# A change to a kernel

A Trainium2 kernel in raw Bass. Each change is traced through the code before it is run; then its result is given, and at the end why.

## The inputs

From the reference program:

~~~python
D_MODEL = 2048
BATCH = 1
SEQ = 256
DEPTH = 1
GRID_W = 64
MIX_WIDTH = D_MODEL
CONV_WIDTH = MIX_WIDTH // 2
NA_HEADS = 16
NA_HEAD_DIM = (MIX_WIDTH - CONV_WIDTH) // NA_HEADS
NA_WIDTH = NA_HEADS * NA_HEAD_DIM
CONV_KERNEL = 31
WIN_ROWS_MAX = 8
WIN_COLS = 16
D_FF = 4 * D_MODEL
IN_COLS = 2 * CONV_WIDTH + 3 * NA_WIDTH
RMS_EPS = 1e-6
LN_EPS = 1e-5
NEG_INF = -1e30
H_A = 8
DQK_A = 128
DV_A = 256
D_A = H_A * DV_A
QK_A = H_A * DQK_A
CHUNK = 64
CONV_K = 4
H_B = 16
D_NOPE = 128
D_ROPE = 64
D_HQK = D_NOPE + D_ROPE
D_VB = 128
D_B = H_B * D_VB
Q_LORA = 512
KV_LORA = 512
Q_BLOCK = 128
ROPE_THETA = 10000.0
EPS = 1e-6
NEG_INF_2 = -1e30
SPLIT_SIZES = (QK_A, QK_A, D_A, D_A, H_A, H_A, D_A, Q_LORA, KV_LORA, D_ROPE, D_B, D_MODEL, D_MODEL)
N_IN = sum(SPLIT_SIZES)
_drawn_inputs = setup_inputs
def setup_inputs(seed=0):
    out = dict(first_inputs(seed))
    for name, value in second_inputs(seed + 1).items():
        if name != "x":
            out[name + "_2"] = value
    return out
def setup_inputs(seed=0):
    import zlib
    import numpy as np
    out = dict(_drawn_inputs(seed))
    spreads = {}
    factors = {'b_dw': 4.26,
     'conv_ln_b': 7.153,
     'rpb': 8.0,
     'norm_g_2': 8.0,
     'mlstm_norm_g_2': 8.0,
     'q_lat_g_2': 8.0,
     'kv_lat_g_2': 8.0,
     'q_norm_g_2': 8.0,
     'k_norm_g_2': 8.0}
    for name, (base, spread) in spreads.items():
        noise = np.random.default_rng([zlib.crc32(name.encode()), seed]).standard_normal(out[name].shape)
        drawn = base * np.exp(spread * noise) if base else spread * noise
        out[name] = __import__('jax').numpy.asarray(drawn.astype(out[name].dtype))
    for name, factor in factors.items():
        out[name] = (out[name] * factor).astype(out[name].dtype)
    return out
~~~

## The kernel

This version passes the check below. Parts that the changes do not touch are left out, as marked.

~~~python
from contextlib import ExitStack
from dataclasses import dataclass
import numpy as np
import concourse.bass as bass
from concourse import mybir
F32 = mybir.dt.float32
F32R = mybir.dt.float32r
I32 = mybir.dt.int32
ALU = mybir.AluOpType
ACT = mybir.ActivationFunctionType
AX = mybir.AxisListType
P = 128
# ... lines 13 to 42 left out
def stripes():
# ... lines 44 to 46 left out
    for n in range(2):
        add(f"gate{n}", "w_in", 2 + n, 16, "A", 0)
# ... lines 49 to 124 left out
        self.sem, self.base = (earlier.sem, earlier.base + base) if later else (earlier, base)
# ... lines 126 to 128 left out
    def wait_ge(self, sem, value):
        if isinstance(sem, Later):
            sem, value = sem.sem, sem.base + value
        if value > self.past.get(sem.name, 0):
            self.engine.wait_ge(sem, value)
            self.past[sem.name] = value
class Chain:
    def __init__(self, sem):
        self.sem, self.n = sem, 0
# ... lines 138 to 141 left out
def two_blocks(nc, d, out):
    with ExitStack() as ctx:
        def sb(name, shape, dt=F32):
            return ctx.enter_context(nc.sbuf_tensor(name, shape, dt))
        def sem(name):
            return ctx.enter_context(nc.semaphore(name))
# ... lines 148 to 179 left out
        by = {s.name: s for s in ST}
# ... lines 181 to 183 left out
        def E(name):
            return 2 * by[name].last + 1
# ... lines 186 to 189 left out
        X0 = ar(4096, 4096).rearrange("p (t n) -> p t n", t=2)
# ... lines 191 to 213 left out
        ROWS = [AR[0:8, 9260 + 256 * i:9516 + 256 * i] for i in range(9)]
        ML_E = [ar(15660 + 384 * i, 384) for i in range(2)]
        ML_S = [ar(16428 + 384 * i, 384) for i in range(2)]
        ROPE_T = [ar(18688 + 64 * i, 64).rearrange("p (t n) -> p t n", t=2) for i in range(3)]
        KTMP = ar(18432, 256).rearrange("p (a t n) -> p a t n", a=2, t=2)
        HQT = ar(4096, 2048).rearrange("p (c n) -> p c n", c=8)
        HKT = ar(6144, 2048).rearrange("p (c n) -> p c n", c=8)
        HQR = ar(8192, 1024).rearrange("p (c n) -> p c n", c=4)
        HKR = ar(9216, 2048).rearrange("p (c a n) -> p c a n", c=4, a=2)
        HV = ar(11264, 2048).rearrange("p (t n) -> p t n", t=2)
        ZB = [ar(13312 + 1024 * i, 1024).rearrange("p (t n) -> p t n", t=2) for i in range(2)]
        SG.append(ar(15360, 1024).rearrange("p (t n) -> p t n", t=2))
        at_p = [ar(16384 + 384 * i, 384) for i in range(3)]
        at_tb = [ar(17536 + 384 * i, 384) for i in range(3)]
        xd = d["x"].rearrange("(t p) n -> p t n", p=P)
        od = out.rearrange("(t p) n -> p t n", p=P)
        ss4_x, ss_x, mix_ss = stat(8), stat(2), stat(8)
        x1_ss, ss_x1, dn_ss, x2_ss, ss_x2 = stat(8), stat(2), stat(8), stat(8), stat(2)
        RS = {}
        for name, w in (("r0", 2), ("ln", 2), ("mix0", 1), ("mix1", 1), ("x1", 2), ("dn0", 1), ("dn1", 1), ("x2", 2),
                         ("lat0", 2), ("lat1", 2),
                        ("q0", 16), ("k00", 8), ("k01", 8), ("q1", 16), ("k10", 8), ("k11", 8)):
            RS[name] = (stat(w), stat(w))
        for h in range(8):
            RS[f"ml{h}"] = (stat(2), stat(2))
        r0h, r2h, ss_t = stat(2), stat(2), stat(2)
        ln6, lnmv = [stat(12), stat(12)], [stat(2), stat(2)]
        na_mx, na_sm, na_rc = ([stat(2) for _ in range(4)] for _ in range(3))
        gqk = stat(1)
        uN, eN, kss = stat(16), stat(16), stat(2)
        ml_dn, ml_ss, ml_t1, ml_sc = ([stat(2) for _ in range(2)] for _ in range(4))
        lat_ss = [stat(2) for _ in range(2)]
        ssq, ssr, ssk = ([stat(16).rearrange("p (t h) -> p t h", t=2) for _ in range(2)] for _ in range(3))
# ... lines 247 to 253 stand in the diff
        d_ys = [sem(f"d_ys{i}") for i in range(4)]
        d_gs = [sem(f"d_gs{i}") for i in range(4)]
        d_ly, d_lg = [sem(f"d_ly{i}") for i in range(2)], [sem(f"d_lg{i}") for i in range(2)]
        d_lx = [sem(f"d_lx{i}") for i in range(4)]
        d_out = sem("d_out")
        s_hi, s_lo, s_mm, half_mm = sem("w_hi"), sem("w_lo"), sem("mm_unit"), sem("half_mm")
        def sems(*names):
            return (sem(n) for n in names)
        X1, X2 = 8, 24
        x_t, u_t, qk_t, na_s, na_t, na_o, ya_t, ln_t, ln2_t = sems(
            "x_t", "u_t", "qk_t", "na_s", "na_t", "na_o", "ya_t", "ln_t", "ln2_t")
        up_t, sm_t, row_t, row_n, ml_s, ml_o, ml_t = sems(
            "up_t", "sm_t", "row_t", "row_n", "ml_s", "ml_o", "ml_t")
        act_own, x_h, x_sq, gate_t, a_c, u_c, cv0, qk_e, qk_c = sems(
            "act_own", "x_h", "x_sq", "gate_t", "a_c", "u_c", "cv0", "qk_e", "qk_c")
        v_e, na_e, na_tc, na_x, ya_h, ln_c, ln_z, ln_th, yc_h = sems(
            "v_e", "na_e", "na_tc", "na_x", "ya_h", "ln_c", "ln_z", "ln_th", "yc_h")
        mx_c, mx_q, up_z, up_h, dn_c, sin_out, qk2_e, qk2_p, qk2_th = sems(
            "mx_c", "mx_q", "up_z", "up_h", "dn_c", "sin_out", "qk2_e", "qk2_p", "qk2_th")
        sm_e, sm_c, row_l, row_x, k_sq, ml_e, ml_q, ml_h, lat_e = sems(
            "sm_e", "sm_c", "row_l", "row_x", "k_sq", "ml_e", "ml_q", "ml_h", "lat_e")
        lat_q, qr_e, uk_c, kr_c = sems(
            "lat_q", "qr_e", "uk_c", "kr_c")
        rs_in, r_half, dve_own, x_l, u_d, cv, upad, na_m, na_r = sems(
            "rs_in", "r_half", "dve_own", "x_l", "u_d", "cv", "upad", "na_m", "na_r")
        ya_l, ln_b, ln_n, ln_y, yc_l, mx_b, mx_a, x_a, up_s, up_l = sems(
            "ya_l", "ln_b", "ln_n", "ln_y", "yc_l", "mx_b", "mx_a", "x_a", "up_s", "up_l")
        dn_a, sin_in, rope, qk2_v, qk2_r, row_i, row_e, row_d, krope = sems(
            "dn_a", "sin_in", "rope", "qk2_v", "qk2_r", "row_i", "row_e", "row_d", "krope")
        v2one, oz_m, ml_a, ml_st, ml_x, ml_l, ya_y, hkr0, zb_c = sems(
            "v2one", "oz_m", "ml_a", "ml_st", "ml_x", "ml_l", "ya_y", "hkr0", "zb_c")
        uq_r, qr_v, qr_s, uk_s, q_sc, uk_m, kr_v, at_b, at_x = sems(
            "uq_r", "qr_v", "qr_s", "uk_s", "q_sc", "uk_m", "kr_v", "at_b", "at_x")
# ... lines 287 to 324 left out
        ORDER = ["r0", "ln", "mix0", "mix1", "x1", "dn0", "dn1", "x2", *(f"ml{h}" for h in range(8)), "lat0", "lat1", "q0", "k00", "k01",
# ... lines 326 to 359 left out
        for n in range(2):
            emptied[f"gate{n}"], emptied[f"a{n}"] = (gate_t, n + 1), (a_c, n + 1)
# ... lines 362 to 384 left out
        B1, B2 = by["up00"].first, by["qk20"].first
        TAIL, HEAD = (B1 - 4, B2 - 4, NU - 4), (B1, B2)
# ... lines 387 to 391 left out
        def slots_and_splits(late=0):
            at = {}
            for v in range(NU):
                slot = 2 * v - 9 if v < RING else done_slot(v - RING)
                at.setdefault(slot + late * (v - 3 in HEAD or v - 4 in HEAD), []).append(v)
            return [(slot, at.get(slot, [])) for slot in range(-9, total_slots)]
        LN = E("v1") + 2
        NA0 = [E("v0") - 4 + 6 * i for i in range(8)] + [E("v1") + (-4, 0, 12, 16, 20, 24, 28, 32)[i] for i in range(8)]
        YA0 = [NA0[7] + 8, NA0[15] + 8]
        LNS = [LN, LN, LN + 1, LN + 1, LN + 4, LN + 4, LN + 6, LN + 6]
# ... lines 402 to 412 left out
        use += [(LNS[k], "ln", k) for k in range(8)]
# ... lines 414 to 427 left out
        def pe(e):
# ... lines 429 to 471 left out
            def u_side():
                for n in range(2):
                    for pair in range(2):
                        yield E(f"a{n}") + 6 + pair
                        b = bank(TBK["u", 2 * n + pair], (u_c, 2 * n + pair + 1))
                        q.wait_ge(d_cst, 16)
# ... lines 478 to 522 left out
            def ln_side():
                for g in range(4):
                    yield LNS[g]
                    t, hf = g // 2, g % 2
                    b = bank(TBK["ln", g], (ln_b, g + 1))
# ... lines 528 to 531 left out
                for pair in range(4):
                    yield LNS[4 + pair]
                    b = bank(TBK["ln", 4 + pair], (ln_z, pair + 1))
# ... lines 535 to 694 left out
            sides = [Side(g) for g in (u_side(), qk_side(), na_side(), ya_side(), ln_side(), norm_side(B1, X1), up_side(),
# ... lines 696 to 718 left out
        def act(e):
# ... lines 720 to 723 left out
                if junk_at[0] is not None:
                    q.wait_ge(*junk_at[0])
                e.activation(junk[:, 0:src.shape[1]], src, ACT.Square, accum_out=into).then_inc(s.sem if isinstance(s, Later) else s, 1)
                junk_at[0] = (s, value)
            def copy_scaled(st, dst, r):
                for t in range(2):
                    ins = e.activation(dst[:, t], gps[st.pair][t][:, 0:dst.shape[2]], ACT.Copy, scale=r[:, t:t + 1])
                return ins
            def tanh_scaled(st, dst, r):
                for t in range(2):
                    ins = e.activation(dst[:, t], gps[st.pair][t][:, :], ACT.Tanh, scale=r[:, t:t + 1])
                return ins
            def two(b):
                return sps[b][:, :].rearrange("p (k n) -> p k n", k=2)
            def turn_hi(T, kt, b, scale=1.0):
                return e.activation(T[:, kt:kt + 2, :], two(b), ACT.Copy, scale=scale)
            def turn_hi_g(T, kt, b, name, i):
                for k in range(2):
                    ins = e.activation(T[:, kt + k, :], sps[b][:, k * 256:(k + 1) * 256], ACT.Copy, scale=vec(name, i + k))
                return ins
            def split(u):
                n = size(u)
                q.wait_ge(d_raw[u % RAW], 16 * (u // RAW + 1))
                if u >= RING:
                    q.wait_ge(s_mm, u - RING + 1)
                e.activation(whi[u % RING][:, 0:n], raw[u % RAW][:, 0:n], ACT.Copy).then_inc(s_hi, 1)
            def x_side():
                for p in range(8):
                    yield 2 * p - 9
                    q.wait_ge(d_xt[p], 16)
                    q.wait_ge(d_vec, 16)
                    for k in range(2):
                        ins = e.activation(ta_hi[:, 2 * p + k, :], XT[:, 2 * p + k, :], ACT.Copy,
# ... lines 757 to 769 stand in the diff
                    yield E(f"a{n}")
                    q.wait_ge(s_mm, mm_of(f"a{n}"))
                    copy_scaled(by[f"a{n}"], SG[2 * n + 1], r0h).then_inc(a_c, 1)
            def u_side():
                for n in range(2):
                    for pair in range(2):
                        yield E(f"a{n}") + 6 + pair
                        b, ct = TBK["u", 2 * n + pair], 4 * n + 2 * pair
                        q.wait_ge(u_t, 2 * n + pair + 1)
                        e.activation(UT[:, ct:ct + 2, 15:271], two(b), ACT.Copy).then_inc(u_c, 1)
                    yield E(f"a{n}") + 8
                    q.wait_ge(upad, 1)
                    q.wait_ge(u_c, 2 * n + 2)
                    q.wait_ge(d_vec, 16)
                    for ct in range(4 * n, 4 * n + 4):
                        e.activation(CV[:, ct, :], UT[:, ct, 0:256], ACT.Identity, scale=vec("w_dw", ct * 31),
                                     bias=vec("b_dw", ct)).then_inc(cv0, 1)
            def qk_side():
                for m, name in enumerate(("q0", "k0", "q1", "k1")):
                    yield E(name)
                    q.wait_ge(s_mm, mm_of(name))
                    q.wait_ge(rs_out, RSI["r0"])
                    if m < 2:
                        q.wait_ge(*((u_d, 1), (u_t, 2))[m])
                    else:
                        q.wait_ge(qk_t, 2 * (m - 2) + 2)
                    copy_scaled(by[name], SG[m % 2], RS["r0"][1]).then_inc(qk_e, 1)
                    for pair in range(2):
                        yield E(name) + 2 + pair
                        b, ct = TBK["qk", 2 * m + pair], 4 * (m // 2) + 2 * pair
                        q.wait_ge(qk_t, 2 * m + pair + 1)
                        q.wait_ge(x_sq, 8)
                        e.activation((KT1 if m % 2 else QT1)[:, ct:ct + 2, :], two(b), ACT.Copy,
                                     scale=1.0 if m % 2 else 0.125).then_inc(qk_c, 1)
            def v_side():
                for n in range(2):
                    yield E(f"v{n}")
                    q.wait_ge(s_mm, mm_of(f"v{n}"))
                    q.wait_ge(rs_out, RSI["r0"])
                    copy_scaled(by[f"v{n}"], V1[:, :, n * 512:(n + 1) * 512], RS["r0"][1]).then_inc(v_e, 1)
# ... lines 810 to 844 left out
            def ln_side():
                for g in range(4):
                    yield LNS[g]
                    b, t, hf = TBK["ln", g], g // 2, g % 2
# ... lines 849 to 851 left out
                for two_at in (0, 2):
                    yield LNS[4 + two_at]
                    for pair in (two_at, two_at + 1):
                        b, z = TBK["ln", 4 + pair], STG[pair % 2]
# ... lines 856 to 919 left out
            def up_side():
                for i in range(16):
# ... lines 922 to 924 left out
                    q.wait_ge(rs_out, RSI["x1"])
# ... lines 926 to 933 left out
                    for t in range(2):
                        ins = e.activation(SG[i % 4][:, t], gps[st.pair][t][:, :], ACT.Relu, scale=RS["x1"][1][:, t:t + 1])
# ... lines 936 to 1216 left out
            sides = [Side(g) for g in (x_side(), glu_side(), u_side(), qk_side(), v_side(), na_side(), ya_side(), ln_side(),
                                       mix_side(), norm_side(B1, X1, (2, 3), (mx_a, 2), (mx_q, 4), mix_ss, "pre_mlp_g", x1_ss),
# ... lines 1219 to 1230 left out
        def dve(e):
            q = Waits(e)
            own = Chain(dve_own)
            def two(b):
                return sps[b][:, :].rearrange("p (k n) -> p k n", k=2)
            def low(u):
                n = size(u)
                r, h, l = raw[u % RAW][:, 0:n], whi[u % RING][:, 0:n], wlo[u % RING][:, 0:n]
                q.wait_ge(s_hi, u + 1)
                if u >= RING:
                    q.wait_ge(s_mm, u - RING + 1)
                e.tensor_tensor(l, r, h.bitcast(F32), ALU.subtract).then_inc(s_lo, 1)
            def turn_lo(hi, lo, kt, b):
                return e.tensor_tensor(lo[:, kt:kt + 2, :], two(b), hi[:, kt:kt + 2, :].bitcast(F32), ALU.subtract)
            def turn_lo_g(hi, lo, kt, b, name, i):
                for k in range(2):
                    ins = e.scalar_tensor_tensor(lo[:, kt + k, :], sps[b][:, k * 256:(k + 1) * 256], vec(name, i + k),
                                                 hi[:, kt + k, :].bitcast(F32), ALU.mult, ALU.subtract)
                return ins
            def mean_of_tile(ss4, t, name):
                into = ss_t[:, t:t + 1]
                q.wait_ge(dve_own, own.then(e.tensor_reduce(into, ss4[:, t::2], AX.X, ALU.add)))
                e.tensor_scalar(RS[name][0], into, 1.0 / 2048, 1e-6, ALU.mult, ALU.add).then_inc(rs_in, 1)
            def mean_of(ss4, ss, name):
                q.wait_ge(dve_own, own.then(e.tensor_reduce(ss, ss4.rearrange("p (c t) -> p t c", t=2), AX.X, ALU.add)))
                e.tensor_scalar(RS[name][0], ss, 1.0 / 2048, 1e-6, ALU.mult, ALU.add).then_inc(rs_in, 1)
            def x_side():
                for p in range(8):
                    yield 2 * p - 9
                    q.wait_ge(x_h, p + 1)
                    for k in range(2):
                        kt = 2 * p + k
                        ins = e.scalar_tensor_tensor(ta_lo[:, kt, :], XT[:, kt, :], vec("pre_mix_g", kt),
                                                     ta_hi[:, kt, :].bitcast(F32), ALU.mult, ALU.subtract)
                    ins.then_inc(x_l, 1)
                yield E("gate0")
# ... lines 1267 to 1276 stand in the diff
                for n in range(2):
                    yield E(f"a{n}")
                    q.wait_ge(a_c, n + 1)
                    e.scalar_tensor_tensor(SG[2 * n + 1], SG[2 * n], 1.0, SG[2 * n + 1], ALU.add, ALU.mult).then_inc(u_d, 1)
            def conv_side():
                k = 0
                for n in range(2):
                    for j in range(1, 31):
                        for ct in range(4 * n, 4 * n + 4):
                            yield max(E(f"a{n}") + 9, E("a0") + 9 + k // 2)
                            if j == 1:
                                q.wait_ge(cv0, ct + 1)
                            else:
                                q.wait_ge(cv, k - 3)
                            e.scalar_tensor_tensor(CV[:, ct, :], UT[:, ct, j:j + 256], vec("w_dw", ct * 31 + j), CV[:, ct, :],
                                                   ALU.mult, ALU.add).then_inc(cv, 1)
                            k += 1
            def na_side():
                parts = [(NA0[i], "m", i) for i in range(16)] + [(NA0[i], "r", i) for i in range(16)]
                for slot, part, i in sorted(parts):
                    yield slot
                    pr, k = i // 2, i % 4
                    if part == "m":
                        q.wait_ge(na_s, i + 1)
                        if i >= 4:
                            q.wait_ge(na_e, i - 3)
                        src = sps[0][:, :]
                        if pr >= 4:
                            q.wait_ge(d_bias[k], 16 * (i // 4 + 1))
                            q.wait_ge(dve_own, own.then(e.tensor_tensor(na_p[k], src, na_p[k], ALU.add)))
                            src = na_p[k]
                        e.tensor_reduce(na_mx[k], src.rearrange("p (h n) -> p h n", h=2), AX.X, ALU.max,
                                        negate=True).then_inc(na_m, 1)
                    else:
# ... lines 1311 to 1321 left out
            def ln_side():
                for g in range(4):
# ... lines 1324 to 1326 left out
                    e.bn_stats(ln6[t][:, 6 * hf:6 * hf + 6], sps[TBK["ln", g]][:, :]).then_inc(ln_b, 1)
# ... lines 1328 to 1331 left out
                for t in range(2):
                    ins = e.tensor_scalar(RS["ln"][0][:, t:t + 1], lnmv[t][:, 1:2], 1e-5, None, ALU.add)
                ins.then_inc(rs_in, 1)
                q.wait_ge(rs_out, RSI["ln"])
                for t in range(2):
                    ins = e.tensor_scalar(LNN[:, t], LNN[:, t], lnmv[t][:, 0:1], RS["ln"][1][:, t:t + 1], ALU.subtract, ALU.mult)
# ... lines 1338 to 1430 left out
            def mix_side():
# ... lines 1432 to 1451 left out
                yield from norm_side(B1, X1, (2, 3), (mx_a, 2), (mx_q, 4), 0, ("mixq", "mix"), mix_ss, "pre_mlp_g",
                                     (x1_ss, ss_x1, "x1"), gained)
            def up_side():
                for i in range(16):
                    st = by[f"up{i // 2}{i % 2}"]
                    yield E(st.name)
                    q.wait_ge(up_z, i + 1)
                    e.tensor_tensor(SG[i % 4], SG[i % 4], SG[i % 4], ALU.mult).then_inc(up_s, 1)
                    for pair in range(2):
                        yield E(st.name) + 3 + pair
                        k = 2 * i + pair
                        q.wait_ge(up_h, k + 1)
                        turn_lo(tb_hi, tb_lo, 8 * (i // 2 % 2) + 4 * (i % 2) + 2 * pair, k % 4).then_inc(up_l, 1)
            def down_side():
                gained = [0]
                for c in range(1, 8):
                    for n in range(4 if c < 7 else 3):
                        st = by[f"down{c}{n}"]
                        yield E(st.name)
                        q.wait_ge(s_mm, st.last + 1)
                        q.wait_ge(dn_c, n + 1)
                        if c > 1:
                            q.wait_ge(dn_a, 4 * (c - 2) + n + 1)
                        add_psum(st, n).then_inc(dn_a, 1)
                        if c == 7:
                            q.wait_ge(d_pg2, 16)
                            q.wait_ge(dn_a, 24 + n + 1)
                            gained[0] = gain(n)
                yield from norm_side(B2, X2, (3,), (dn_a, 27), (dn_q, 6), 2, ("down7", "dn"), dn_ss, "norm_g_2",
                                     (x2_ss, ss_x2, "x2"), gained)
                yield E("down73") + 14
                q.wait_ge(rs_out, RSI["x2"])
                e.tensor_scalar(r2h, RS["x2"][1], 0.5, None, ALU.mult).then_inc(r_half, 1)
            def rope_side():
# ... lines 1486 to 1491 stand in the diff
                    a = own.then(e.tensor_scalar(ang[:, t], CST[:, C_INVF:C_INVF + 32], pf[:, t:t + 1], None, ALU.mult))
                m, lim = 12582912.0, 3.1415925
                c1, c2 = 6.28125, 1.93500518798828125e-3
                c3 = 2 * np.pi - c1 - c2
                for which in range(2):
                    yield E("down00") + 2 + 4 * which
                    q.wait_ge(dve_own, a)
                    a = own.then(e.tensor_scalar(kk, ang, float(1 / (2 * np.pi)), 0.25 * which, ALU.mult, ALU.add))
                    q.wait_ge(dve_own, a)
                    a = own.then(e.tensor_scalar(kk, kk, m, m, ALU.add, ALU.subtract))
                    yield E("down00") + 3 + 4 * which
                    q.wait_ge(dve_own, a)
                    a = own.then(e.scalar_tensor_tensor(red, kk, -c1, ang, ALU.mult, ALU.add))
                    q.wait_ge(dve_own, a)
                    a = own.then(e.scalar_tensor_tensor(red, kk, -c2, red, ALU.mult, ALU.add))
                    q.wait_ge(dve_own, a)
                    a = own.then(e.scalar_tensor_tensor(red, kk, -c3, red, ALU.mult, ALU.add))
                    q.wait_ge(dve_own, a)
                    a = own.then(e.tensor_scalar(red, red, float(np.pi / 2) * which, lim, ALU.add, ALU.min))
                    q.wait_ge(dve_own, a)
                    e.tensor_scalar(red, red, -lim, None, ALU.max).then_inc(sin_in, 1)
                    yield E("down00") + 5 + 4 * which
                    q.wait_ge(sin_out, which + 1)
                    if which == 0:
                        e.tensor_scalar(SN[:, :, 0:32], SN[:, :, 32:64], -1.0, None, ALU.mult).then_inc(rope, 1)
                    else:
                        e.tensor_copy(CS[:, :, 32:64], CS[:, :, 0:32]).then_inc(rope, 1)
            def qk2_side():
                yield E("qk20") - 2
                q.wait_ge(x_a, 16)
                e.memset(V2[:, :, :, 256:258], 1.0).then_inc(v2one, 1)
                for k in range(2):
                    zeroed = own.then(e.memset(PRE[k][:, :, 0:3], 0.0))
# ... lines 1525 to 1565 left out
                e.tensor_scalar(li, sps[1][0:8, 0:256], gb[:, 0:1], None, ALU.add)
                e.tensor_scalar(fp, sps[1][0:8, 256:512], gb[:, 1:2], None, ALU.add).then_inc(row_i, 1)
                yield E("small") + 12
                q.wait_ge(row_l, 1)
                q.wait_ge(row_i, 1)
                q.wait_ge(dve_own, own.then(e.scalar_tensor_tensor(lf, fp, 0.0, ab, ALU.min, ALU.subtract)))
                q.wait_ge(dve_own, ones)
                q.wait_ge(dve_own, own.then(e.tensor_tensor_scan(F, one, lf, 0.0, ALU.mult, ALU.add)))
                q.wait_ge(dve_own, own.then(e.tensor_tensor(u, li, F, ALU.subtract)))
                q.wait_ge(dve_own, own.then(e.tensor_tensor_scan(M, u, u, 0.0, ALU.max, ALU.max)))
                e.tensor_tensor(en, F, M, ALU.add).then_inc(row_e, 1)
                yield E("small") + 26
                q.wait_ge(row_n, 1)
                e.tensor_copy(uN, sps[0][:, 0:16])
                e.tensor_copy(eN, sps[0][:, 16:32]).then_inc(row_d, 1)
            def oz_side():
                for n in range(4):
                    yield E(f"za{n}")
                    b = SG[n % 2]
                    q.wait_ge(za_e, n + 1)
                    e.scalar_tensor_tensor(b, b, 1.0, SG[2], ALU.add, ALU.mult).then_inc(oz_m, 1)
                    q.wait_ge(oz_m, 2 * n + 1)
                    e.scalar_tensor_tensor(b, SG[3], 1.0, b, ALU.add, ALU.mult).then_inc(oz_m, 1)
            def ml_side():
                mk = CST[:, C_MASKT:C_MASKT + P].unsqueeze(1).to_broadcast([P, 2, P])
                for n in range(4):
                    parts = []
                    for h in (2 * n, 2 * n + 1):
                        parts += [(ML0[h], "a", h), (ML0[h], "s", h), (ML0[h] + 4, "x", h), (ML0[h] + 4, "y", h)]
                    parts += [(ML0[2 * n + 1] + 8 + 2 * pair, "t", pair) for pair in range(2)]
                    for slot, part, h in sorted(parts):
                        yield slot
                        i = h % 2
# ... lines 1599 to 1604 stand in the diff
                            e.tensor_tensor(E3[:, 0:3:2, :], mk, sps[1][:, 0:256].rearrange("p (c n) -> p c n", c=2),
                                            ALU.subtract).then_inc(ml_a, 1)
                        elif part == "s":
                            q.wait_ge(ml_e, h + 1)
                            if h >= 2:
                                q.wait_ge(ml_o, h - 1)
                            e.scalar_tensor_tensor(ML_S[i], sps[0][:, 0:384], float(P ** -0.5) * 0.25, ML_E[i], ALU.mult,
                                                   ALU.mult).then_inc(ml_st, 1)
                        elif part == "x":
                            q.wait_ge(ml_q, 2 * h + 2)
                            q.wait_ge(row_d, 1)
                            for t in range(2):
                                a = own.then(e.tensor_scalar(t1[:, t:t + 1], sps[2 + t][:, 256:257], -1.0,
                                                             eN[:, 8 * t + h:8 * t + h + 1], ALU.mult, ALU.max))
                            q.wait_ge(dve_own, a)
                            for t in range(2):
                                a = own.then(e.tensor_tensor(dn[:, t:t + 1], sps[2 + t][:, 256:257], t1[:, t:t + 1], ALU.max))
                            q.wait_ge(dve_own, a)
                            q.wait_ge(dve_own, own.then(e.reciprocal(dn, dn)))
                            q.wait_ge(dve_own, own.then(e.tensor_tensor(t1, dn, dn, ALU.mult)))
                            q.wait_ge(dve_own, own.then(e.tensor_tensor(t1, t1, ss, ALU.mult)))
                            e.tensor_scalar(RS[f"ml{h}"][0], t1, 1.0 / 256, 1e-6, ALU.mult, ALU.add).then_inc(rs_in, 1)
                        elif part == "y":
                            c0 = i * 256
                            q.wait_ge(rs_out, RSI[f"ml{h}"])
                            q.wait_ge(dve_own, own.then(e.scalar_tensor_tensor(sc, dn, 0.5, RS[f"ml{h}"][1], ALU.mult, ALU.mult)))
                            q.wait_ge(oz_m, 2 * n + 2)
                            for t in range(2):
                                o = SG[n % 2][:, t, c0:c0 + 256]
                                ins = e.scalar_tensor_tensor(o, sps[2 + t][:, 0:256], sc[:, t:t + 1], o, ALU.mult, ALU.mult)
                            ins.then_inc(ml_x, 1)
                        else:
                            q.wait_ge(ml_h, 2 * n + h + 1)
# ... lines 1638 to 1726 left out
                    yield E(st.name)
                    s, b = ssk[hf][:, :, 4 * n:4 * n + 4], SG[UK[i]]
                    q.wait_ge(uk_e, i + 1)
                    head_squares(b, 4, s, uk_s, i + 1)
                    q.wait_ge(uk_s, i + 1)
                    q.wait_ge(k_sq, 2)
                    for t in range(2):
                        a = own.then(e.tensor_scalar(v[:, 4 * t:4 * t + 4], s[:, t], kss[:, t:t + 1], None, ALU.add))
                    q.wait_ge(dve_own, a)
                    e.tensor_scalar(v, v, 1.0 / 192, 1e-6, ALU.mult, ALU.add).then_inc(rs_in, 1)
                    yield E(st.name) + 4
                    heads = b.rearrange("p t (h n) -> p (t h) n", h=4)
                    q.wait_ge(rs_out, RSI[f"k{hf}{n}"])
                    e.tensor_tensor(heads, heads, r.unsqueeze(2).to_broadcast([P, 8, P]), ALU.mult).then_inc(uk_m, 1)
                    if n == 1:
                        yield E(st.name) + 8
                        q.wait_ge(krope, 1)
                        q.wait_ge(*squares.pop())
                        for m in range(2):
                            rk = RS[f"k{hf}{m}"][1].rearrange("p (t h) -> p t h", t=2)
                            for t in range(2):
                                ins = e.tensor_tensor(SG[4][:, t, 256 * m:256 * m + 256].rearrange("p (h n) -> p h n", h=4),
                                                      KROPE[:, t].unsqueeze(1).to_broadcast([P, 4, 64]),
                                                      rk[:, t].unsqueeze(2).to_broadcast([P, 4, 64]), ALU.mult)
                        ins.then_inc(kr_v, 1)
            def at_side():
                parts = [(AT0[i], "m", i) for i in range(16)] + [(AT0[i], "r", i) for i in range(16)]
                for slot, part, i in sorted(parts + [(AT0[i] + 6, "x", i) for i in range(16)]):
                    yield slot
                    hf, h, k, n = i // 8, i % 8, i % 3, i // 4
                    pb, mx, nb = at_p[k], at_mx[k], at_nb[k]
                    if part == "m":
                        q.wait_ge(at_s, i + 1)
# ... lines 1760 to 1765 stand in the diff
                        q.wait_ge(dve_own, own.then(e.tensor_reduce(mx[:, 1:2], pb[:, 128:384], AX.X, ALU.max)))
                        q.wait_ge(q_sc, hf + 1)
                        e.scalar_tensor_tensor(nb, mx, -1.0, RS[f"q{hf}"][1].rearrange("p (t h) -> p t h", t=2)[:, :, h],
                                               ALU.mult, ALU.mult).then_inc(at_b, 1)
                    elif part == "r":
                        q.wait_ge(at_e, i + 1)
                        if i >= 3:
                            q.wait_ge(at_x, i - 2)
                        e.reciprocal(at_rc[k], at_sm[k]).then_inc(at_r.sem, 1)
                    else:
                        c = (h % 4) * P
                        q.wait_ge(at_o, i + 1)
                        q.wait_ge(at_r, i + 1)
                        q.wait_ge(zb_c, n + 1)
                        for t in range(2):
                            o = ZB[n % 2][:, t, c:c + P]
                            ins = e.scalar_tensor_tensor(o, sps[1][:, t * P:(t + 1) * P], at_rc[k][:, t:t + 1], o, ALU.mult,
                                                         ALU.mult)
                        ins.then_inc(at_x, 1)
            def ao_side():
                for n in range(4):
                    for pair in range(2):
                        yield AO0[n] + 2 * pair
                        k = 2 * n + pair
                        q.wait_ge(ao_h, k + 1)
                        turn_lo(tb_hi, tb_lo, 2 * k, TBK["ao", k]).then_inc(ao_l.sem, 1)
            def y_side():
                for part in range(2):
                    for n in range(4):
                        st, k = by[f"yb{part}{n}"], 4 * part + n
                        g, y = SG[k % 2], SG[2 + n % 2]
                        yield E(st.name)
                        q.wait_ge(s_mm, st.last + 1)
# ... lines 1799 to 1814 left out
                for n in range(4):
                    st, x = by[f"out{n}"], SG[OUT[n]]
                    for t in range(2):
                        if n < 3:
                            yield E(st.name)
                            q.wait_ge(s_mm, st.last + 1)
                        else:
                            yield E(st.name) - 4 + 4 * t
                            if t == 0:
                                q.wait_ge(half_mm, 4)
                            else:
                                q.wait_ge(s_mm, NU)
                        q.wait_ge(d_lx[n], 16)
                        e.tensor_tensor(x[:, t], x[:, t], gps[st.pair][t][:, :], ALU.add).then_inc(out_a.sem, 1)
            q.wait_ge(d_vec, 16)
            own.then(e.tensor_tensor(gqk, vec("gqn"), vec("gkn"), ALU.mult))
            sides = [Side(g) for g in (x_side(), glu_side(), na_side(), ya_side(), conv_side(), ln_side(), mix_side(), up_side(),
                                       down_side(), rope_side(), qk2_side(), row_side(), oz_side(), ml_side(), ya2_side(),
                                       lat_side(), zb_side(), uqr_side(), uqn_side(), ukn_side(), at_side(), ao_side(),
                                       y_side(), out_side())]
            for slot, units in slots_and_splits(1):
                for g in sides:
                    g.upto(slot)
                for u in units:
                    low(u)
            for g in sides:
                g.upto(END)
        def pool(e):
            q = Waits(e)
            before = []
            def alone(ins, s, value):
                ins.then_inc(s, 1)
                before.append((s, value))
            def last_done():
# ... lines 1849 to 1855 stand in the diff
                for i, name in enumerate(ORDER):
                    yield at[name]
                    v, r = RS[name]
                    q.wait_ge(rs_in, i + 1)
                    last_done()
                    alone(e.tensor_tensor(r, v, half[:, 0:v.shape[1]], ALU.pow), rs_out, i + 1)
            def km_side():
                for pr in range(8):
                    m = E(f"k{pr // 4}") + 4 + (pr % 4) // 2
                    yield m if pr < 2 else max(m, NA0[2 * pr - 3])
                    km = na_km[pr % 2]
                    q.wait_ge(qk_c, 4 * (pr // 4) + 2 + (pr % 4) // 2 + 1)
                    if pr >= 2:
                        q.wait_ge(na_s, 2 * (pr - 2) + 2)
                    for k, (p, c) in enumerate(((0, 0), (64, 256))):
                        last_done()
                        alone(e.tensor_copy(km[p:p + 64, c:c + 256], KT1[p:p + 64, pr, :]), km_f, 2 * pr + k + 1)
            def bias_side():
                for i in range(16):
                    yield E("k0") if i < 4 else NA0[i - 4] + 4
                    if i >= 4:
                        q.wait_ge(na_t, i - 3)
                    e.dma_start(na_p[i % 4], d["bias"][i // 2, i % 2]).then_inc(d_bias[i % 4], 16)
            def x_side():
                yield E("mixc2") + 2
                q.wait_ge(na_s, 16)
                q.wait_ge(mx_b, 2)
                for c in range(4):
                    e.dma_start(XR[:, :, c * 512:(c + 1) * 512], xd[:, :, c * 512:(c + 1) * 512]).then_inc(d_xr, 16)
                yield E("mixc2") + 6
                q.wait_ge(na_o, 16)
                q.wait_ge(mx_b, 3)
                e.dma_start(PG, d["post_mix_g"]).then_inc(d_pg, 16)
# ... lines 1889 to 1899 left out
        def sync(e):
# ... lines 1901 to 1909 left out
            def load_xt(p):
                e.dma_start(XT[:, 2 * p:2 * p + 2, :], d["xt"][:, 2 * p:2 * p + 2, :]).then_inc(d_xt[p], 16)
# ... lines 1912 to 1935 left out
                    if k < 2:
                        q.wait_ge(d_gs[2 + k], 16)
                        q.wait_ge(uk_t, 6 + 2 * k)
                    else:
                        q.wait_ge(yb_s, k - 1)
                    q.wait_ge(d_gs[n], 16)
                    e.dma_start(SG[k % 2], kept("gs", n)).then_inc(d_lg[k % 2], 16)
                    q.wait_ge(d_ys[n], 16 + 16 * part)
                    if k in (2, 3):
                        q.wait_ge(d_ys[k - 2], 32)
                    elif k in (4, 5):
                        q.wait_ge(d_ys[k - 2], 32)
                    elif k > 5:
                        q.wait_ge(yt_t, 2 * (k - 6) + 2)
                    e.dma_start(SG[2 + n % 2], kept("ys", n)).then_inc(d_ly[n % 2], 16)
                    if part == 0:
                        yield E(f"yb0{n}")
                        q.wait_ge(yb_s, k + 1)
                        e.dma_start(kept("ys", n), SG[2 + n % 2]).then_inc(d_ys[n], 16)
            def out_side():
                after = ((kr_t, 4), (yb_s, 7), (yb_s, 8), (yt_t, 6))
                for n in range(4):
                    yield 2 * by[f"out{n}"].first - 1
                    q.wait_ge(d_x2s, 64)
                    q.wait_ge(*after[n])
                    e.dma_start(SG[OUT[n]], kept("x2s", n)).then_inc(d_lx[n], 16)
            def store_side():
                for n in range(4):
                    for t in range(2):
                        yield E(f"out{n}") if n < 3 else E("out3") - 4 + 4 * t
                        q.wait_ge(out_a, 2 * n + t + 1)
                        e.dma_start(od[:, t, n * 512:(n + 1) * 512], SG[OUT[n]][:, t]).then_inc(d_out, 16)
            def x_side():
# ... lines 1969 to 1980 stand in the diff
            sides = [Side(g) for g in (x_side(), gain_side(), x2_side(), spill_side(), y_side(), out_side(), store_side())]
            for slot, units in slots_and_splits():
                for g in sides:
                    g.upto(slot)
                for u in units:
                    if u + RAW < NU:
                        load(u + RAW)
            for g in sides:
                g.upto(END)
            q.wait_ge(d_out, 128)
        block = ctx.enter_context(nc.Block())
        @block.sync
        def _(eng):
            sync(eng)
        @block.scalar
        def _(eng):
            act(eng)
        @block.vector
        def _(eng):
            dve(eng)
        @block.gpsimd
        def _(eng):
            pool(eng)
        @block.tensor
        def _(eng):
            pe(eng)
def _tiles(w):
    k, n = w.shape
    return w.reshape(k // 256, 2, 128, n // 512, 512).transpose(3, 0, 2, 1, 4).reshape(n // 512, k // 256, 128, 1024)
def _cols(v):
    return v.reshape(-1, 128).T
def kernel(**inputs):
    import concourse.bacc as _bacc
# ... lines 2014 to 2091 left out
~~~

## The check

Each version is built for the chip and then run in the instruction-level simulator with its race detector on. The run must end, and the outputs must be finite and agree with the reference within bounds. A version can fail by a data race, a semaphore race, a deadlock, NaN or inf, wrong values, a read of memory that it has not written, or a refusal by the build. The simulator fills memory that was never written with NaN and refuses most reads of bytes that still belong to an earlier tile.

## Change 1, to the kernel above

~~~diff
--- before.py
+++ after.py
@@ -247,7 +247,6 @@
         at_mx, at_nb, at_sm, at_rc = ([stat(2) for _ in range(3)] for _ in range(4))
         d_raw = [sem(f"d_raw{i}") for i in range(RAW)]
         d_xt = [sem(f"d_xt{i}") for i in range(8)]
-        d_x = sem("d_x")
         d_cst, d_vec, d_pos, d_xr, d_pg, d_pg2, d_x2s = (sem(n) for n in (
             "d_cst", "d_vec", "d_pos", "d_xr", "d_pg", "d_pg2", "d_x2s"))
         d_bias = [sem(f"d_bias{i}") for i in range(4)]
@@ -757,13 +756,13 @@
                                            scale=vec("pre_mix_g", 2 * p + k))
                     ins.then_inc(x_h, 1)
                 for c in range(4):
-                    yield 20 + c
-                    q.wait_ge(d_x, 64)
+                    yield 10 + 3 * c
+                    q.wait_ge(d_xt[c], 32)
                     for t in range(2):
                         square_sum(X0[:, t, c * 512:(c + 1) * 512], ss4_x[:, 2 * c + t:2 * c + t + 1], x_sq, 2 * c + t + 1)
             def glu_side():
                 for n in range(2):
-                    yield E(f"gate{n}") + 12 * (n == 0)
+                    yield E(f"gate{n}") + 8 * (n == 0)
                     q.wait_ge(s_mm, mm_of(f"gate{n}"))
                     q.wait_ge(r_half, 1)
                     tanh_scaled(by[f"gate{n}"], SG[2 * n], r0h).then_inc(gate_t, 1)
@@ -1267,10 +1266,10 @@
                 q.wait_ge(x_l, 8)
                 e.memset(UT[:, :, 0:15], 0.0)
                 e.memset(UT[:, :, 271:286], 0.0).then_inc(upad, 1)
-                yield 24
+                yield 21
                 q.wait_ge(x_sq, 8)
                 mean_of(ss4_x, ss_x, "r0")
-                yield 26
+                yield 23
                 q.wait_ge(rs_out, RSI["r0"])
                 e.tensor_scalar(r0h, RS["r0"][1], 0.5, None, ALU.mult).then_inc(r_half, 1)
             def glu_side():
@@ -1486,6 +1485,7 @@
                 pf = PS[:, 66:68]
                 ang, kk, red = ROPE_T
                 yield E("down00") + 1
+                q.wait_ge(d_cst, 16)
                 q.wait_ge(d_pos, 16)
                 q.wait_ge(dve_own, own.then(e.tensor_copy(pf, POS[:, :])))
                 for t in range(2):
@@ -1599,6 +1599,7 @@
                         t1, sc, dn, ss = ml_t1[i], ml_sc[i], ml_dn[i], ml_ss[i]
                         if part == "a":
                             E3 = ML_E[i].rearrange("p (c n) -> p c n", c=3)
+                            q.wait_ge(d_cst, 16)
                             q.wait_ge(ml_s, h + 1)
                             if h >= 2:
                                 q.wait_ge(ml_st, h - 1)
@@ -1760,6 +1761,7 @@
                         if i >= 3:
                             q.wait_ge(at_t, i - 2)
                             q.wait_ge(at_b, i - 2)
+                        q.wait_ge(d_cst, 16)
                         e.tensor_tensor(pb, sps[0][:, 0:384], CST[:, C_MASK:C_MASK + 384], ALU.add).then_inc(at_m.sem, 1)
                         q.wait_ge(at_m, i + 1)
                         e.tensor_reduce(mx[:, 0:1], pb[:, 0:128], AX.X, ALU.max)
@@ -1849,7 +1851,7 @@
                 if before:
                     q.wait_ge(*before.pop())
             def root_side():
-                at = {"r0": 24, "ln": LN + 2, "mix0": 2 * B1 - 5, "mix1": 2 * B1 - 1, "x1": 2 * B1 + 10,
+                at = {"r0": 21, "ln": LN + 2, "mix0": 2 * B1 - 5, "mix1": 2 * B1 - 1, "x1": 2 * B1 + 10,
                       "dn0": 2 * B2 - 5, "dn1": 2 * B2 - 1, "x2": 2 * B2 + 10,
                       "lat0": E("cq"), "lat1": E("ckv"), "q0": E("uqn01"), "k00": E("ukn00"), "k01": E("ukn01"),
                       "q1": E("uqn11"), "k10": E("ukn10"), "k11": E("ukn11"), **{f"ml{h}": ML0[h] + 4 for h in range(8)}}
@@ -1969,12 +1971,12 @@
                 for p in range(4, 8):
                     yield 2 * p - 17
                     load_xt(p)
-                yield 4
+                yield 0
                 e.dma_start(CST[:, :], d["cst"]).then_inc(d_cst, 16)
                 e.dma_start(POS[:, :], d["pos"]).then_inc(d_pos, 16)
                 for c in range(4):
-                    yield 9 + 2 * c
-                    e.dma_start(X0[:, :, c * 512:(c + 1) * 512], xd[:, :, c * 512:(c + 1) * 512]).then_inc(d_x, 16)
+                    yield 1 + 3 * c
+                    e.dma_start(X0[:, :, c * 512:(c + 1) * 512], xd[:, :, c * 512:(c + 1) * 512]).then_inc(d_xt[c], 16)
             for p in range(4):
                 load_xt(p)
                 load(p)
~~~

### Trace

1. The hunks in order.
 - The semaphore `d_x` is dropped.
 - ACT `x_side`: slots 20..23 become 10, 13, 16, 19; the wait `d_x` 64 becomes `d_xt[c]` 32. It reads X0 and writes `ss4_x`, junk and `x_sq`.
 - ACT `glu_side`: gate0 moves from E+12 to E+8.
 - DVE `x_side`: yields 24/26 become 21/23 (`ss_x`, `RS["r0"]`, `r0h`).
 - DVE `rope_side`, `ml_side` and `at_side`: each gains `q.wait_ge(d_cst, 16)`.
 - Pool `root_side`: r0 moves from 24 to 21.
 - Sync `x_side`: CST/POS move from slot 4 to 0; X0 chunks from 9, 11, 13, 15 to 1, 4, 7, 10, incrementing `d_xt[c]`.

2. Values of the shared semaphore. `load_xt(p)` gives `d_xt[p]` +16 for p = 0..7. Chunk c = 0..3 now adds 16 to `d_xt[c]`, so `d_xt[0..3]` end at 32 and `d_xt[4..7]` at 16. ACT waits 16 in `q.wait_ge(d_xt[p], 16)`, then 32 in `q.wait_ge(d_xt[c], 32)`. `Waits.past` holds 16 for that name, so the 32 wait is emitted. The total of 32 needs both DMAs in full, so X0 chunk c has landed before its two squares. The old wait of 64 covered all four chunks; each square reads only columns c*512..c*512+511, the same range as chunk c. The read range matches the wait.

3. Can the wait for 16 be met by a mixture? The Trainium skill's DMA page says two DMAs in flight on one semaphore may fill the count with partial completions. The question is therefore whether sync issues chunk c only after XT pair c has landed. Sync initially issues `load_xt(0)..load_xt(3)` with `load(0)..load(3)`, then walks slots, issuing `load(u + RAW)` for units at slots -9, -7, -5, -3 and so on. The body of `load` is left out. `raw[u % RAW]` is read by `split(u)` on ACT and by `low(u)` on DVE, so in the version that passes a reload must be ordered behind those reads, which means `s_lo` reaching u+1 or an equivalent.

4. Following that chain for c = 0. ACT waits `d_xt[0]` 16 in slot -9. `split(0)` is also in slot -9; with sides run before units, as printed for DVE and sync, it follows that wait and increments `s_hi`. DVE `low(0)` waits `s_hi` 1 and increments `s_lo`. Sync's reload at slot -9 follows `low(0)`, long before slot 1. For c = 3, the ACT wait and `split(3)` are at slot -3, and the reload of that unit is at slot -3 on sync, while chunk 3 goes out at slot 10. Chunks 1 and 2 at slots 4 and 7 are covered likewise. Thus the first DMA on each semaphore was complete and observed before the second is issued. The same one-semaphore-many-loads pattern is on `d_raw[u % RAW]` with waits `16 * (u // RAW + 1)`. The ACT loop and `load` bodies are left out, so this closes by the raw buffer's reuse rather than by a printed wait.

5. Does an earlier X0 write hit bytes still in use? X0 is `ar(4096, 4096)`. The definition of XT is left out; its 16 × 256 elements are 4096 columns. Printed hints: the UT memset waits `x_l` 8, which fits UT lying over XT, while QT1/KT1 writes wait `x_sq` 8, which fits them lying over X0. That points to XT and X0 being disjoint. No printed line puts an early reader in columns 4096..8191 before slot 9. The later users still sit behind `x_sq` 8, which now comes earlier but still after all eight squares. No overlap shows in the printed lines.

6. CST and POS at slot 0. Nothing printed writes CST or POS before. PE keeps `q.wait_ge(d_cst, 16)`. The three new DVE waits are for a count that one DMA alone reaches, with no later increment, so they cannot block once that DMA lands.

7. Squares at 10, 13, 16, 19. `square_sum` waits `junk_at[0]` between uses of junk; the first has none, as before. Outputs are columns 2c, 2c+1 of `ss4_x`, 0..7, and `x_sq` reaches 8. DVE reads them after `q.wait_ge(x_sq, 8)`. Junk's address is left out; only ACT is printed writing it.

8. Slot numbers of the mean. `_tiles` makes units of 256 rows, so 2048 rows give 8 units per gate stripe; if gate0 is the first stripe, its last is 7 and E is 15. DVE then does the UT memset at 15, the mean at 21 and `r0h` at 23. ACT's tanh is at 15+8 = 23, behind `r_half` 1. If E were instead 31, DVE would run its mean at 31 and ACT the tanh at 39; either order is consistent.

9. Is there a cycle? ACT slot 10 needs sync slot 1; sync slot 1 needs reloads from slots below 1, hence ACT and DVE work below 1. ACT slot 19 needs chunk 3 at sync slot 10, which needs units of slots below 10. DVE 21 needs ACT 19; Pool 21 needs `rs_in` 1 from DVE 21; DVE 23 needs `rs_out` from Pool; ACT 23 needs DVE 23. DVE before its `r0h` needs only `s_hi` from ACT slots up to 22. Every edge points backwards, even with splits one slot late for `low`.

10. Order within Pool: r0 is still first in ORDER, so `rs_in` 1 and `RSI["r0"]` pair as before. The tanh reads `r0h` behind `r_half`, and its SG[0] write therefore follows all X0 squares. `gate_t` counts are unchanged, so PSUM release by `emptied` keeps its numbers.

11. Removing `d_x`: its only printed waiter and incrementer are both in the diff. A use in a left-out line cannot be checked, but the unified change replaces both ends.

12. Weighing. The riskiest new access is the second increment on `d_xt[0..3]`, which could let the wait for 16 pass early. It is closed by the raw-buffer chain `d_xt` wait → `split` → `q.wait_ge(s_hi, u + 1)` → `s_lo` → reload on sync, and by the full-count wait `q.wait_ge(d_xt[c], 32)` for X0. The residue is the left-out `load` body and arena addresses. The forecast is that the version passes.

Verdict before the run: it passes the check (chance of passing: 85 in 100).

### Result

The version passed the check.

## Why change 1 passed

A near version failed with a semaphore race:

~~~text
SemaphoreRace: Activation (I-2415) waits for semaphore $112 d_x >= 32, which can be met by SP (I-88) (incremented it to 32) and also by SP (I-99) (incremented it to 64): on hardware the wait may pass after either.
~~~

From that version to this one:

~~~diff
--- before.py
+++ after.py
@@ -248,5 +248,4 @@
         d_raw = [sem(f"d_raw{i}") for i in range(RAW)]
         d_xt = [sem(f"d_xt{i}") for i in range(8)]
-        d_x = sem("d_x")
         d_cst, d_vec, d_pos, d_xr, d_pg, d_pg2, d_x2s = (sem(n) for n in (
             "d_cst", "d_vec", "d_pos", "d_xr", "d_pg", "d_pg2", "d_x2s"))
@@ -759,5 +758,5 @@
                 for c in range(4):
                     yield 10 + 3 * c
-                    q.wait_ge(d_x, 16 * (c + 1))
+                    q.wait_ge(d_xt[c], 32)
                     for t in range(2):
                         square_sum(X0[:, t, c * 512:(c + 1) * 512], ss4_x[:, 2 * c + t:2 * c + t + 1], x_sq, 2 * c + t + 1)
@@ -1978,5 +1977,5 @@
                 for c in range(4):
                     yield 1 + 3 * c
-                    e.dma_start(X0[:, :, c * 512:(c + 1) * 512], xd[:, :, c * 512:(c + 1) * 512]).then_inc(d_x, 16)
+                    e.dma_start(X0[:, :, c * 512:(c + 1) * 512], xd[:, :, c * 512:(c + 1) * 512]).then_inc(d_xt[c], 16)
             for p in range(4):
                 load_xt(p)
~~~

The easiest place to break is the count that tells ACT an X0 chunk has landed. The near version put all four chunk DMAs on `d_x` and waited `16 * (c + 1)`. Its message says the wait for 32 can be met by SP I-88, which takes the count to 32, and also by I-99, which takes it to 64; these are likely the second and fourth chunk loads. The Trainium skill's DMA page gives the rule: a DMA's 16 increments come from engines that finish independently, so a later DMA in flight can fill an earlier threshold.

Here `.then_inc(d_xt[c], 16)` gives each chunk its own semaphore, which already carries one XT load. Two loads bring it to exactly 32, so `q.wait_ge(d_xt[c], 32)` needs both complete, and chunk c is the only X0 data the two squares read.

The remaining risk is the earlier `q.wait_ge(d_xt[p], 16)`, which the chunk load could also help meet. For p = 0 to 3 it stands at ACT slots -9 to -3, while the chunks go out at sync slots 1, 4, 7 and 10. Likely the reuse of `raw[u % RAW]` orders them: ACT's wait, `split`, `low`, then sync's reload. The wait inside `load` is not printed. The pass agrees with that order.

On a chip. No chip run of this version is shown, and a pass in the simulator leaves that open.

The trace in hindsight. Steps 2 to 4 decided it: the full count of 32, then the question whether a mixture could meet the wait for 16, which is the near version's kind of fault.

Step 9 is false in "DVE before its `r0h` needs only `s_hi`": printed DVE code also waits `x_h` up to 8, `x_sq` 8, `rs_out`, and `s_mm` in `low` once `u >= RING`. No cycle follows from these. "Every edge points backwards" is also too strong: by the step's own list, Pool 21 needs DVE 21 and ACT 23 needs DVE 23, which are edges within one slot.

Step 4 rested on the left-out bodies of `load` and of ACT's slot loop. Step 5 guessed that XT and X0 are disjoint; step 8 took gate0 as the first stripe only as one of two cases. The pass shows that the checker found no race, cycle or bad overlap there; it does not show which line orders the reloads.

To carry over. When several DMAs share a semaphore, check that each wait needs the full total of every DMA issued on it, or that each DMA it does not count is ordered after that wait or after the increments that it counts.
